# A change to a kernel

A Trainium2 kernel in raw Bass. Each change is traced through the code before it is run; then its result is given, and at the end why.

## The inputs

From the reference program:

~~~python
D_MODEL = 1024
BATCH = 1
SEQ = 256
DEPTH = 2
HEAD_DIM = 64
ROT_DIM = HEAD_DIM // 4
ROPE_THETA = 500000.0
NORM_EPS = 1e-6
Q_BLOCK = 128
D_FF = 2816
NEG_INF = -1e30
A_GROUPS = 4
A_CHUNK = 128
A_WIDTH = A_GROUPS * HEAD_DIM
B_HEADS = 12
B_KV_HEADS = 3
B_WIDTH = B_HEADS * HEAD_DIM
B_KV_WIDTH = B_KV_HEADS * HEAD_DIM
CMP_LEN = 32
CMP_STRIDE = 16
CMP_HIDDEN = 256
SLC_BLOCK = 64
SLC_TOPN = 8
WINDOW = 512
N_BRANCH = 3
FORCE_SCORE = 1e4
C_HEADS = 8
C_WIDTH = C_HEADS * HEAD_DIM
IDX_HEADS = 4
IDX_DIM = 32
IDX_ROT = IDX_DIM // 4
DSA_TOPK = 256
D_HEADS = 8
D_WIDTH = D_HEADS * HEAD_DIM
MOBA_BLOCK = 256
MOBA_TOPK = 3
EVEN_SPLITS = (2 * A_WIDTH, B_WIDTH) + (B_KV_WIDTH,) * 6 + (B_HEADS * N_BRANCH,)
ODD_SPLITS = (C_WIDTH, HEAD_DIM, HEAD_DIM, IDX_HEADS * IDX_DIM, IDX_DIM, IDX_HEADS, D_WIDTH, D_WIDTH, D_WIDTH)
EVEN_IN = sum(EVEN_SPLITS)
ODD_IN = sum(ODD_SPLITS)
MIX_OUT = A_WIDTH + B_WIDTH
N_EVEN = (DEPTH + 1) // 2
N_ODD = DEPTH // 2
DEPTH_2 = 1
def setup_inputs(seed=0):
    out = dict(first_inputs(seed))
    for name, value in second_inputs(seed + 1).items():
        if name != "x":
            out[name + "_2"] = value
    return out
def setup_inputs(seed=0):
    import zlib
    import numpy as np
    out = dict(_drawn_inputs(seed))
    spreads = {}
    factors = {'ev_cmp_pos_k': 4.312,
     'g_mix_2': 3.409,
     'w1_2': 3.445,
     'w2_2': 3.109,
     'a0_2': 3.999,
     'k_k_2': 62.1,
     'k_a_2': 2.902,
     'lnx_g_2': 58.16,
     'lnx_b_2': 40.218,
     'b_rgate_2': 34.49,
     'b_igate_2': 18.587,
     'g_ffn_2': 2.749,
     'b_rg_2': 6.04,
     'b_re_2': 27.786,
     'g_final_2': 28.014,
     'conv_b_2': 7.695,
     'b_ada_f_2': 3.105}
    for name, (base, spread) in spreads.items():
        noise = np.random.default_rng([zlib.crc32(name.encode()), seed]).standard_normal(out[name].shape)
        drawn = base * np.exp(spread * noise) if base else spread * noise
        out[name] = jnp.asarray(drawn.astype(out[name].dtype))
    for name, factor in factors.items():
        out[name] = (out[name] * factor).astype(out[name].dtype)
    return out
~~~

## The kernel

This version passes the check below. Parts that the changes do not touch are left out, as marked.

~~~python
from contextlib import ExitStack
import numpy as np
import concourse.bass as bass
from concourse import mybir
ALU = mybir.AluOpType
ACT = mybir.ActivationFunctionType
F32 = mybir.dt.float32
F32R = mybir.dt.float32r
I32 = mybir.dt.int32
U32 = mybir.dt.uint32
AX = mybir.AxisListType
P = 128
T = 256
D = 1024
NEG = -1e30
RING = 4
SLOT = 2048
def ada_at(tag, u):
    return tag in ("f1_0", "f2_0", "f1_1", "f2_1") and (4 if tag == "f1_0" else 0) < u < 10
SPLIT_TAGS = {a + b for a in ("f1_0", "f2_0", "f1_1", "f2_1") for b in "gud"} | {"evin", "evout", "odin", "odout", "win2", "wout2"}
NAR = 29984
SRING = 5
N_EXP = 32
PAIRS = N_EXP // 2
# ... lines 25 to 31 stand in the diff
def expert_loads():
    o = []
    for i in range(NR + 1):
        for x in range(2):
            if i < NR:
                o.extend([(i, x, j) for j in tiles(i)])
        if i:
            o.extend([(i - 1, 2, j) for j in tiles(i - 1)])
    return o
def slot_order():
    o = []
    ada = [0]
    def units(tag, n):
        for u in range(n):
            o.extend([(tag + "g", u), (tag + "u", u), (tag + "d", u)])
            if ada_at(tag, u) and ada[0] < 32:
                o.append(("ada", ada[0]))
                ada[0] += 1
    units("f1_0", 11)
    o.extend([("evin", g, a) for g in range(5) for a in range(2)])
    o.extend([("cmpk", 0), ("cmpv", 0), ("cmpk", 1), ("cmpv", 1)])
    o.extend([("evout", g) for g in range(4)])
    units("f2_0", 11)
    units("f1_1", 11)
    o.extend([("odin", g, a) for g in range(5) for a in range(2)])
    o.extend([("odout", g) for g in range(4)])
    units("f2_1", 11)
    assert ada[0] == 32
    o.extend([("win2", g) for g in range(18)])
    o.extend([("pb", g) for g in range(2)] + [("pa", g) for g in range(2)])
    o.extend([("wout2", g) for g in range(4)])
    return o
def weight_rows():
    return slot_order() + [("moe" + x, e) for e in range(N_EXP) for x in "abd"] + [("c", 0)]
COLS = [
# ... lines 67 to 85 left out
COFF, NCOL = offsets(COLS)
KOFF, NCON = offsets(CONSTS)
# ... lines 88 to 121 left out
    def wait_ge(self, sem, value):
        if self.seen.get(id(sem), 0) < value:
            self.seen[id(sem)] = value
            self.eng.wait_ge(sem, value)
# ... lines 126 to 135 left out
SPLIT_NORM = {"f1_0": 0, "nm_0": 1, "f2_0": 2, "f1_1": 3, "nm_1": 4, "f2_1": 5, "mix2": 6}
XRES = {"f1_0": 0, "evout": 4, "f2_0": 8, "f1_1": 12, "odout": 16, "f2_1": 20, "wout2": 24, "moe": 28}
def split_tables(order):
    slots = [i for i, k in enumerate(order) if k[0] in SPLIT_TAGS]
    place, before, user, cyc = [], [], {}, 0
    for i in slots:
        cyc = (cyc + 1) % SRING
        if order[i][0] == "win2" and cyc < 2:
            cyc = 2
        if order[i] == ("odout", 0):
            cyc = 2
        if order[i][0] == "wout2":
            cyc = (2, 3, 0, 1)[order[i][1]]
        place.append(cyc)
        before.append(user.get(cyc))
        user[cyc] = len(place) - 1
    return slots, place, before
def build(nc, W, S, K, XI, POS, OUT):
    with ExitStack() as ctx:
        def sb(name, shape, dt=F32):
            return ctx.enter_context(nc.sbuf_tensor(name, shape, dt))
        def signals(names):
            return [ctx.enter_context(nc.semaphore(n)) for n in names.split()]
        order, rows = slot_order(), weight_rows()
        Z = nc.dram_tensor("slot_rows", (2 * T, D), F32, kind="Internal").ap()
        split_slots, split_place, split_before = split_tables(order)
        at = {order[i]: n for n, i in enumerate(split_slots)}
        ring = sb("ring", [P, RING, SLOT])
        with ExitStack() as c2:
            c2.enter_context(nc.sbuf_tensor("CGAP", [P, COFF["sgu_wT"][0]], F32))
            XW = c2.enter_context(nc.sbuf_tensor("XW", [P, 2, 2048], F32R))
            GT = c2.enter_context(nc.sbuf_tensor("GT", [P, 1024], F32R))
            HID = c2.enter_context(nc.sbuf_tensor("HID", [P, 2, 256], F32))
            c2.enter_context(nc.sbuf_tensor("KGAP", [P, NCOL + KOFF["madd0"][0] - COFF["sgu_wT"][0] - 4096 - 1024 - 512], F32))
            RG = c2.enter_context(nc.sbuf_tensor("RG", [P, NCON - KOFF["madd0"][0] + 2048], F32))
# ... lines 171 to 177 stand in the diff
            SENDS = c2.enter_context(nc.sbuf_tensor("SENDS", [P, 2, 1024], F32))
        cols = sb("cols", [P, NCOL])
        cons = sb("cons", [P, NCON])
        SQ = sb("SQ", [P, 8, T])
        XT = sb("XT", [P, 8, T])
        RS = sb("RS", [P, T])
        pos = sb("pos", [P, 2], I32)
        small = sb("small", [P, 512])
        acc = sb("acc", [P, 2, 256])
        with ExitStack() as c2:
            AR = c2.enter_context(nc.sbuf_tensor("AR", [P, NAR], F32))
        with ExitStack() as c2:
            HH = c2.enter_context(nc.sbuf_tensor("HH", [P, 8, T], F32R))
            HL = c2.enter_context(nc.sbuf_tensor("HL", [P, 8, T], F32R))
            AH = c2.enter_context(nc.sbuf_tensor("AH", [P, 4, T], F32R))
            AL = c2.enter_context(nc.sbuf_tensor("AL", [P, 4, T], F32R))
            AF = c2.enter_context(nc.sbuf_tensor("AF", [P, 4, 2, T], F32))
            c2.enter_context(nc.sbuf_tensor("WGAP", [P, NAR - 8192 - SRING * 4096], F32))
            WH = c2.enter_context(nc.sbuf_tensor("WH", [P, SRING, SLOT], F32R))
            WL = c2.enter_context(nc.sbuf_tensor("WL", [P, SRING, SLOT], F32R))
        with ExitStack() as c2:
            c2.enter_context(nc.sbuf_tensor("OGAP", [P, 5120], F32))
            OH = c2.enter_context(nc.sbuf_tensor("OH", [P, 8, T], F32R))
            OL = c2.enter_context(nc.sbuf_tensor("OL", [P, 8, T], F32R))
        with ExitStack() as c2:
            c2.enter_context(nc.sbuf_tensor("MGAP", [P, NAR - 640], F32))
            MK = c2.enter_context(nc.sbuf_tensor("MK", [P, 640], F32R))
        ps = ctx.enter_context(nc.psum_tensor("ps", [P, 8, 512], F32))
        d_pos, d_x, d_x2, d_ones, d_cons, d_cols, d_mats, d_out = signals("d_pos d_x d_x2 d_ones d_cons d_cols d_mats d_out")
        d_ring = signals("d_ring0 d_ring1 d_ring2 d_ring3")
        (v_own,) = signals("v_own")
        a_wh, v_wl, p_raw = signals("a_wh v_wl p_raw")
        (v_w0,) = signals("v_w0")
        a_sq, p_ss, a_rms, v_xn, a_hh, v_hl, v_eps = signals("a_sq p_ss a_rms v_xn a_hh v_hl v_eps")
        v_sq, v_rs, v_gu = signals("v_sq v_rs v_gu")
        p_gu, a_silu, v_mul, a_ah, v_al, p_dn, p_res, v_x = signals("p_gu a_silu v_mul a_ah v_al p_dn p_res v_x")
# ... lines 214 to 233 left out
        p_sx, p_xt, a_xh, v_xl, p_xs, a_xs, v_xs, a_xw = signals("p_sx p_xt a_xh v_xl p_xs a_xs v_xs a_xw")
        p_th, v_rm, a_os, v_os, p_sc = signals("p_th v_rm a_os v_os p_sc")
        d_wa, d_wb, d_wd = (d_x, d_x2, d_pos), (d_ones, d_cons, d_cols), (d_mats, d_ring[0], d_ring[1])
        d_mgu, d_md, d_sent = signals("d_mgu d_md d_sent")
        d_zero, d_back = d_ring[2], d_ring[3]
# ... lines 239 to 255 left out
        def carve(*segs):
            segs = [list(x) for x in segs]
            def get(n):
                for sg_ in segs:
                    if sg_[1] - sg_[0] >= n:
                        sg_[0] += n
                        return AR[:, sg_[0] - n:sg_[0]]
# ... lines 263 to 271 left out
        def place_read(n):
            k = order[split_slots[n]]
            tag, u = k[0], k[1]
            if tag[:-1] in FFNS:
                f = FFNS.index(tag[:-1])
                if tag[-1] in "gu":
                    return p_gu, 22 * f + 2 * u + 2
# ... lines 279 to 303 left out
        def dve_split_part(v, q, n, c):
# ... lines 305 to 310 left out
            elif n == 0:
# ... lines 312 to 320 left out
        TMP = AR[:, 2048:4096].rearrange("p (k t) -> p k t", k=8)
        DG = AR[:, 6144:6656].rearrange("p (n t) -> p n t", n=4)
# ... lines 323 to 331 left out
        def pe_two_norms(pe, q):
            q.wait_ge(v_mod, 32)
            q.wait_ge(v_sq, 20)
            for k in range(8):
                q.wait_ge(a_sq, 24 + k // 2 + 1)
                for th in range(2):
                    m = pe.matmul(ps[:, 6 + th, 0:2], SQ[:, k, th * 128:(th + 1) * 128], on2[:, k, :], start=k == 0, stop=k == 7)
# ... lines 339 to 348 left out
        def act_two_norms(act, q, x, shift):
            act.activation(warm, epsc, ACT.Sqrt)
            for i in range(4):
                q.wait_ge(*x(i))
                act.activation(SQ[:, 2 * i:2 * i + 2, :], XT[:, 2 * i:2 * i + 2, :], ACT.Square).then_inc(*q.up(a_sq))
# ... lines 354 to 362 left out
            for i in range(4):
                q.wait_ge(v_xn, i + 1)
                for k in (2 * i, 2 * i + 1):
                    ins = act.activation(SQ[:, k, :], SQ[:, k, :], ACT.Identity, bias=shift[:, k:k + 1])
                ins.then_inc(*q.up(a_sh))
                q.wait_ge(a_sh, i + 1)
                act.activation(HH[:, 2 * i:2 * i + 2, :], SQ[:, 2 * i:2 * i + 2, :], ACT.Copy).then_inc(*q.up(a_hh))
# ... lines 370 to 373 left out
        def dve_two_norms(v, q):
# ... lines 375 to 386 left out
            for i in range(5):
                if i < 4:
                    q.wait_ge(a_sq, 28 + i + 1)
                    q.wait_ge(p_row, 1)
                    v.tensor_tensor(SQ[:, 2 * i:2 * i + 2, :], TMP[:, 2 * i:2 * i + 2, :], ps[:, 5, 0:T].unsqueeze(1).broadcast_to([P, 2, T]), ALU.mult).then_inc(*q.up(v_xn))
                if i:
                    j = 2 * i - 2
                    q.wait_ge(a_hh, 4 * SPLIT_NORM["mix2"] + i)
                    v.tensor_tensor(HL[:, j:j + 2, :], SQ[:, j:j + 2, :], HH[:, j:j + 2, :].bitcast(F32), ALU.subtract).then_inc(*q.up(v_hl))
# ... lines 396 to 398 left out
        def pe_last_norm(pe, q):
            q.wait_ge(a_os, SENT + 2 * (NR - SENT))
            q.wait_ge(v_os, SENT + 2 * (NR - SENT))
            for k in range(8):
                q.wait_ge(a_sq, 36 + k // 2 + 1)
                for th in range(2):
                    m = pe.matmul(ps[:, 6 + th, 0:1], SQ[:, k, th * 128:(th + 1) * 128], KC("ones", 0, 1), start=k == 0, stop=k == 7)
# ... lines 406 to 408 left out
        def act_last_norm(act, q, x, gain, shift):
            act.activation(warm, epsc, ACT.Sqrt)
            for i in range(4):
                q.wait_ge(*x(i))
                act.activation(SQ[:, 2 * i:2 * i + 2, :], XT[:, 2 * i:2 * i + 2, :], ACT.Square).then_inc(*q.up(a_sq))
            q.wait_ge(p_ss, 9)
            act.activation(r1, ps[:, 6:8, 0:1].rearrange("p b n -> p (b n)"), ACT.Sqrt, scale=1.0 / D, bias=epsc).then_inc(*q.up(a_rms))
            for i in range(4):
                for k in (2 * i, 2 * i + 1):
                    ins = act.activation(SQ[:, k, :], XT[:, k, :], ACT.Copy, scale=gain[:, k:k + 1])
                ins.then_inc(*q.up(a_sq))
            for i in range(4):
                q.wait_ge(v_xn, 4 + i + 1)
                for k in (2 * i, 2 * i + 1):
                    ins = act.activation(SQ[:, k, :], SQ[:, k, :], ACT.Identity, bias=shift[:, k:k + 1])
                ins.then_inc(*q.up(a_sh))
        def dve_last_norm(v, q):
# ... lines 426 to 429 left out
            for i in range(4):
                q.wait_ge(a_sq, 40 + i + 1)
                q.wait_ge(p_row, 3)
                x = SQ[:, 2 * i:2 * i + 2, :]
# ... lines 434 to 439 left out
        def pe_late_norm(pe, q, tag, columns=False):
            q.wait_ge(*((d_ones, 16) if tag == "f1_0" else (d_cons, 16)))
            q.wait_ge(v_sq, 3 * LATE[tag] + 3)
            if columns:
                for th in range(2):
                    m = pe.matmul(ps[:, 7, th:th + 1], SQ[:, 0, th * 128:th * 128 + 128], KC("ones", 0, 1), start=True, stop=True)
            else:
                m = pe.matmul(ps[:, 7, 0:T], KC("ones"), SQ[:, 0, :], start=True, stop=True)
            m.then_inc(*q.up(p_ss))
        def act_late_norm(act, q, tag, x, gain, before=(), between=(), columns=False):
# ... lines 450 to 457 left out
            for i in range(4):
                act.activation(SQ[:, 2 * i:2 * i + 2, :], XT[:, 2 * i:2 * i + 2, :], ACT.Square).then_inc(*q.up(a_sq))
# ... lines 460 to 468 left out
        def act_first_norm(act, q):
# ... lines 470 to 479 left out
            for i in range(4):
                act.activation(SQ[:, 2 * i:2 * i + 2, :], XT[:, 2 * i:2 * i + 2, :], ACT.Square).then_inc(*q.up(a_sq))
# ... lines 482 to 494 left out
        def dve_late_norm(v, q, tag, before=(), between=(), columns=False):
# ... lines 496 to 498 left out
            for w in (4, 2, 1):
                q.own()
                v.tensor_tensor(SQ[:, 0:w, :], SQ[:, 0:w, :], SQ[:, w:2 * w, :], ALU.add).then_inc(*q.up(v_sq))
# ... lines 502 to 512 left out
        def unit_splits(tag, u, j):
# ... lines 514 to 516 left out
            elif u == 10:
                ns = () if j else (s + 3,) if tag == "f2_1" else (s + 4,)
            elif (tag, u) in ada_of or tag != "f1_0":
# ... lines 520 to 523 left out
        def pe_units(pe, q, tag, gu_bank, out_bank):
# ... lines 525 to 542 left out
            if tag == "f1_0":
# ... lines 544 to 551 left out
                for j in range(2):
# ... lines 553 to 555 left out
                    m.then_inc(*q.up(p_gu))
                down(0, 0)
            for u in range(tag == "f1_0", n):
                g_at, u_at = at[(tag + "g", u)], at[(tag + "u", u)]
                for j in range(2):
# ... lines 561 to 576 left out
                    m.then_inc(*q.up(p_gu))
# ... lines 578 to 617 left out
        def dve_first_unit(v, q):
            for i in range(2):
                q.wait_ge(p_gu, i + 1)
# ... lines 621 to 633 left out
        def dve_units(v, q, tag):
            n, h0, d0 = 11, half0(tag), down0(tag)
            for i in range(2 * (tag == "f1_0"), 2 * n):
# ... lines 637 to 639 left out
                q.wait_ge(p_gu, h0 + i + 1)
# ... lines 641 to 661 left out
        CR = SQ[:, 4:8, :].rearrange("p k t -> p (k t)")
        drop = (SQ[:, 0:4, :].rearrange("p k t -> p (k t)"), AR[:, 8192:9216])
# ... lines 664 to 691 left out
        def dve_tables(v, q):
# ... lines 693 to 707 left out
            c2 = float(np.float32(np.round((2 * np.pi - c1) * 2 ** 20) / 2 ** 20))
            c3 = float(2 * np.pi - c1 - c2)
            for c in (c1, c2, c3):
# ... lines 711 to 853 left out
        SB = SQ[:, :, :].rearrange("p (a b) t -> p a (b t)", a=2)
# ... lines 855 to 1048 left out
        kct = [AR[:, o:o + T] for o in [RB + 18432 + i * T for i in range(5)] + [RB + 9728]]
# ... lines 1050 to 1052 left out
        QN = AR[:, RB + 8192:RB + 9728].rearrange("p (n t) -> p n t", n=12)
# ... lines 1054 to 1056 left out
        eTmp = AR[:, RB + 18432:RB + 19008]
        kv2 = SQ[:, 0:6, :].rearrange("p k t -> p (k t)").rearrange("p (a w h c d) -> p a w h c d", a=2, w=2, h=3, c=2)
# ... lines 1059 to 1400 left out
        oTmp = AR[:, 4096 + 4680:RB]
        IT = SQ[0:64, 0:3, :].rearrange("p k t -> p (k t)").rearrange("p (n t) -> p n t", n=6)
        wk = acc.rearrange("p a n -> p (a n)")[:, 0:384]
        rl = SQ[:, 3:7, :].rearrange("p k t -> p (k t)")
# ... lines 1405 to 1461 left out
        def pe_odd(pe, q):
            q.wait_ge(v_z, 9)
            pe_proj_tile(pe, q, "odin", 8)
            def free(q, i):
# ... lines 1466 to 1469 left out
                elif i == 0:
                    q.wait_ge(v_z, 10)
                elif i == 1:
                    copied(q, 16)
                elif i == 2:
# ... lines 1475 to 1580 left out
        F0 = AR[:, RB + SRING * SLOT:RB + SRING * SLOT + 4096]
# ... lines 1582 to 1596 left out
        CU = SQ[:, 0:4, :]
        PP = xm[:, 4:8, :]
        Rr, Kr, Vr = RKV[:, 0:4, :], RKV[:, 4:8, :], RKV[:, 8:12, :]
        KKn = AR[:, 2048:3072].rearrange("p (c t) -> p c t", c=4)
        PPe, mid, emid = small[:, 472:476], small[:, 476:484].rearrange("p (c j) -> p c j", j=2), small[:, 484:488]
        TM = {nm: x.rearrange("p c t -> p (c t)").rearrange("p (j c t) -> p j c t", j=2, c=4)
              for nm, x in zip("bkav", (LW, xm[:, 0:4, :], xm[:, 4:8, :], SQ[:, 0:4, :]))}
# ... lines 1604 to 1607 left out
        TT2 = [x.rearrange("p c t -> p (c t)").rearrange("p (i t) -> p i t", i=8) for x in (Rr, SQ[:, 4:8, :])]
# ... lines 1609 to 1634 left out
        def pe_win2(pe, q):
            for g in range(18):
# ... lines 1637 to 1640 left out
                elif g - 4 < 8:
# ... lines 1642 to 1700 left out
        def dve_win2(v, q):
            n0 = at[("win2", 0)]
            for g in range(18):
# ... lines 1704 to 1752 left out
                if g == 14:
                    q.own()
                    v.tensor_tensor(DX[:, :, 1:T], SQ[:, :, 0:T - 1], SQ[:, :, 1:T], ALU.subtract).then_inc(*q.up(v_own))
                    v.tensor_scalar(DX[:, :, 0:1], SQ[:, :, 0:1], -1.0, None, ALU.mult).then_inc(*q.up(v_own))
# ... lines 1757 to 1762 left out
        def lora_mix(v, q, n):
            q.own()
            for k in range(8):
                v.scalar_tensor_tensor(out=MIXES[n][:, k, :], in0=DX[:, k, :], scalar=C("mu_wag", 8 * n + k, 8 * n + k + 1), in1=SQ[:, k, :],
# ... lines 1767 to 1787 left out
        def pe_second(pe, q):
# ... lines 1789 to 1821 left out
            for c2, way in ((0, 0), (0, 1), (2, 0), (2, 1)):
                for c in (c2, c2 + 1):
# ... lines 1824 to 2145 left out
                q.wait_ge(a_mh, n + 1)
                v.tensor_tensor(OL[:, c, :], MG[:, c, :], OH[:, c, :].bitcast(F32), ALU.subtract).then_inc(*q.up(v_ml))
                dve_split_part(v, q, 179, n)
        get = carve((8192, RB), (15136, 15648))
        LG = get(2 * 36).rearrange("p (a n) -> p a n", a=2)
        st8 = get(8 * 2).rearrange("p (n a) -> p n a", a=2)
        L8, G8, W8 = [get(16).rearrange("p (a n) -> p a n", a=2) for _ in range(3)]
        le = LG[:, :, 4:36].rearrange("p a (g e) -> p a g e", g=4)
        lg = LG[:, :, 0:4]
        eg = get(8).rearrange("p (a g) -> p a g", a=2)
        gm1 = get(8).rearrange("p (a g) -> p a g", a=2)
        EW = get(80).rearrange("p (a n) -> p a n", a=2)
        EL_ = EW[:, :, 0:32].rearrange("p a (g e) -> p a g e", g=4)
        ELf = EW[:, :, 0:32]
        WKf = get(80).rearrange("p (a n) -> p a n", a=2)
        M8 = get(32).rearrange("p (a n) -> p a n", a=2)
        sel2 = get(64).rearrange("p (a n) -> p a n", a=2)
        CB = get(128)
        PB = get(128).rearrange("p (a n) -> p a n", a=4)
        t1 = get(64).rearrange("p (a n) -> p a n", a=2)
        ne, oe, oc = get(32), get(32), get(32)
        cmp, tmp = [get(256).rearrange("p (k e) -> p k e", k=8) for _ in range(2)]
        fv, fn, fs, fe = [get(8) for _ in range(4)]
        ST, EN = get(40), get(40)
        sid, sok, idv, M, zrow, zno = [get(20) for _ in range(6)]
        zidx = get(20).bitcast(U32)
        ints = get(48).bitcast(I32)
        wrow = get(24)
        wrows = get(24).bitcast(U32)
        warm3 = small[:, 491:492]
        slot1 = RG[:, 0:512]
        moreth = RG[:, 512:768].rearrange("p (k e) -> p k e", k=8)
        experts = RG[:, 768:800]
        kvec = RG[:, 800:808]
        pcol = RG[:, 808:809]
# ... lines 2181 to 2190 stand in the diff
        XS = AR[:, RB:RB + 8 * 576].rearrange("p (k s) -> p k s", k=8)
        ZB = [AR[:, o:o + SLOT].rearrange("p (a d) -> p a d", a=2) for o in (4096, 6144)]
        zeros = S12
        XWR = (AR[:, 14112:15136].rearrange("p (k s) -> p k s", k=8), XWR1)
        HT = acc.rearrange("p b (c s) -> p b c s", c=2)
        U0, D0 = 88, 84
        row0 = rows.index(("moea", 0))
        loads = expert_loads()
        zeroed, back = [16 * sum(1 for s in range(len(order)) if s % RING == b) for b in (2, 3)]
        wout_ring = [split_slots[at[("wout2", g)]] for g in range(4)]
        base, end = PB[:, 2, :], PB[:, 3, :]
        def pool_tables(pool, q):
            q.wait_ge(v_ml, 4)
            q.wait_ge(p_raw, 8)
            pool.memset(zeros, 0.0).then_inc(*q.up(g_mr))
            pool.iota(slot1, [[1, 512]], base=1, channel_multiplier=0, allow_small_or_imprecise_dtypes=True)
            pool.iota(moreth, [[1, 8], [0, 32]], base=0, channel_multiplier=0, allow_small_or_imprecise_dtypes=True)
            pool.iota(experts, [[1, 32]], base=0, channel_multiplier=0, allow_small_or_imprecise_dtypes=True)
            pool.iota(kvec, [[1, 8]], base=0, channel_multiplier=0, allow_small_or_imprecise_dtypes=True)
            pool.iota(wrow0, [[0, 8], [128, 3]], base=128 * row0, channel_multiplier=1, allow_small_or_imprecise_dtypes=True)
            pool.iota(pcol, [[0, 1]], base=0, channel_multiplier=1, allow_small_or_imprecise_dtypes=True).then_inc(*q.up(g_mr))
            q.wait_ge(p_pr, 12)
            pool.memset(XS[:, :, 512:576], 0.0).then_inc(*q.up(g_mr))
        shift2 = MOD[:, 24:32]
        wsh = acc.rearrange("p b n -> p (b n)")[:, 0:288].rearrange("p (k n) -> p k n", k=8)
        lgc = acc.rearrange("p b n -> p (b n)")[:, 288:324]
        SX = HID.rearrange("p b n -> p (b n)")
        def dve_shift(v, q):
            v.tensor_tensor(wsh, C("wre").rearrange("p (k n) -> p k n", k=8), shift2.unsqueeze(2).broadcast_to([P, 8, 36]), ALU.mult).then_inc(*q.up(v_lc))
        def pe_shift(pe, q):
            q.wait_ge(v_lc, 1)
            q.wait_ge(v_ml, 4)
            for k in range(8):
                m = pe.matmul(ps[:, 7, 64:100], KC("ones"), wsh[:, k, :], start=k == 0, stop=k == 7)
            m.then_inc(*q.up(p_lc))
        def dve_shift_row(v, q):
            q.wait_ge(p_lc, 1)
            v.tensor_tensor(lgc, ps[:, 7, 64:100], C("bre"), ALU.add).then_inc(*q.up(v_lc))
        def pe_pair(pe, q, p):
            q.wait_ge(a_xg, p + 1)
            q.wait_ge(v_lc, 2)
            q.wait_ge(v_x, 24 + p + 1)
            for th in range(2):
                for k in (2 * p, 2 * p + 1):
                    m = pe.matmul(ps[:, 4 + th, 0:36], SQ[:, k, th * 128:(th + 1) * 128], C("wre", 36 * k, 36 * k + 36), start=k == 0, stop=k == 7)
# ... lines 2236 to 2245 left out
        def pe_turn_pair(pe, q, p):
            for th in range(2):
                for kk in range(2):
                    w = 2 * th + kk
                    m = pe.transpose(ps[:, p, w * 128:(w + 1) * 128], SQ[:, 2 * p + kk, th * 128:(th + 1) * 128], ident)
            m.then_inc(*q.up(p_xt))
        def act_pair(act, q, p):
            q.wait_ge(*xr("wout2")(p))
            for k in (2 * p, 2 * p + 1):
                ins = act.activation(SQ[:, k, :], XT[:, k, :], ACT.Copy, scale=gm[:, 8 + k:9 + k])
# ... lines 2256 to 2259 left out
        def pe_routing(pe, q):
# ... lines 2261 to 2281 left out
            for k in range(8):
                if k == 6:
                    q.wait_ge(a_xs, 1)
                elif k == 7:
# ... lines 2286 to 2294 left out
        def pe_rows(pe, q):
            for n, dg in enumerate((SD, CD)):
                q.wait_ge(v_mr, 9 + n)
                pe.matmul(ps[:, n, :], KC("ones"), dg.rearrange("p s a n -> p (s a n)"), start=True, stop=True).then_inc(*q.up(p_mr))
        def act_routing(act, q):
# ... lines 2300 to 2303 left out
            for n in range(4):
                g, th = divmod(n, 2)
                q.wait_ge(p_xt, 2 * g + 2)
# ... lines 2307 to 2322 left out
        def dve_routing(v, q):
# ... lines 2324 to 2346 left out
                ins = v.max(M8[:, a, 0:8], EW[:, a, :])
            ins.then_inc(*q.up(v_own))
            q.own()
            v.tensor_copy(M8[:, :, 8:10], M8[:, :, 0:2]).then_inc(*q.up(v_own))
            q.own()
            for a in range(2):
                ins = v.match_replace(WKf[:, a, :], M8[:, a, 8:16], EW[:, a, :], -3e38)
            ins.then_inc(*q.up(v_own))
            q.own()
            v.tensor_scalar(sel2, WKf[:, :, 0:32], -2e38, None, ALU.is_lt).then_inc(*q.up(v_mr))
            for n in range(4):
                g, th = divmod(n, 2)
                q.wait_ge(a_xh, 2 * g + 2)
                lo_, hi_ = [XK[:, h, th, g * 512:g * 512 + 512].rearrange("p (b n) -> p b n", b=2) for h in (1, 0)]
                v.scalar_tensor_tensor(out=lo_, in0=ps[:, 2 * g:2 * g + 2, th * 256:th * 256 + 256], scalar=RC[:, th:th + 1], in1=hi_.bitcast(F32),
                                       op0=ALU.mult, op1=ALU.subtract).then_inc(*q.up(v_xl))
            q.wait_ge(p_mr, 3)
            v.memset(base[:, 0:1], 0.0)
            v.tensor_copy(PB[:, 0:2], ps[:, 6, 128:192].rearrange("p (a n) -> p a n", a=2))
            v.tensor_copy(PB[:, 2:4].rearrange("p a n -> p (a n)")[:, 1:64], ps[:, 6, 193:256]).then_inc(*q.up(v_mr))
            q.own()
            v.tensor_tensor(t1, PB[:, 0:2, :], sel2, ALU.mult).then_inc(*q.up(v_own))
            q.own()
            v.tensor_reduce(st8[:, 4, :], t1, AX.X, ALU.max).then_inc(*q.up(v_own))
            v.tensor_reduce(st8[:, 5, :], t1, AX.X, ALU.add).then_inc(*q.up(v_own))
            q.own()
            v.tensor_tensor(st8[:, 5, :], st8[:, 5, :], st8[:, 4, :], ALU.subtract).then_inc(*q.up(v_own))
            q.own()
            q.wait_ge(g_mr, 2)
            for a in range(2):
                v.tensor_scalar(g0[:, a, :], slot1, st8[:, 5, a:a + 1], None, ALU.is_equal).then_inc(*q.up(v_own))
                q.own()
                v.scalar_tensor_tensor(out=Gv[:, a, :], in0=slot1, scalar=st8[:, 4, a:a + 1], in1=g0[:, a, :], op0=ALU.is_equal, op1=ALU.add).then_inc(*q.up(v_mr))
            v.tensor_copy(ints[:, 0:32], base).then_inc(*q.up(v_mr))
# ... lines 2381 to 2387 stand in the diff
                v.tensor_scalar(XS[:, k, 0:512], ps[:, XS_BANKS[k], :], shift2[:, k:k + 1], None, ALU.add).then_inc(*q.up(v_xs))
            sorted_odd(1)
            v.tensor_tensor(t1, t1, st8[:, 4, :].unsqueeze(2).broadcast_to([P, 2, 32]), ALU.is_equal).then_inc(*q.up(v_own))
            sorted_odd(3)
            q.wait_ge(a_mr, 2)
            v.tensor_reduce(st8[:, 1, :], eg, AX.X, ALU.add).then_inc(*q.up(v_own))
            q.own()
            v.reciprocal(st8[:, 1, :], st8[:, 1, :]).then_inc(*q.up(v_own))
            q.wait_ge(a_mr, 3)
            v.tensor_tensor(ELf, ELf, sel2, ALU.mult).then_inc(*q.up(v_own))
            sorted_odd(5)
            q.own()
            v.tensor_reduce(st8[:, 2, :], ELf, AX.X, ALU.add).then_inc(*q.up(v_own))
            q.own()
            v.reciprocal(st8[:, 2, :], st8[:, 2, :]).then_inc(*q.up(v_own))
            q.own()
            v.tensor_tensor(st8[:, 2, :], st8[:, 2, :], st8[:, 1, :], ALU.mult).then_inc(*q.up(v_own))
            q.own()
            v.tensor_tensor(ELf, ELf, st8[:, 2, :].unsqueeze(2).broadcast_to([P, 2, 32]), ALU.mult).then_inc(*q.up(v_own))
            sorted_odd(7)
            q.own()
            v.tensor_tensor(t1, t1, ELf, ALU.mult).then_inc(*q.up(v_own))
            q.own()
            v.tensor_reduce(st8[:, 6, :], t1, AX.X, ALU.add).then_inc(*q.up(v_own))
            v.tensor_tensor(ELf, ELf, t1, ALU.subtract).then_inc(*q.up(v_own))
            q.own()
            v.tensor_reduce(st8[:, 7, :], ELf, AX.X, ALU.add).then_inc(*q.up(v_own))
            q.own()
            v.tensor_tensor(CD, ident.unsqueeze(1).unsqueeze(1).broadcast_to([P, 2, 2, 128]), st8[:, 6:8, :].unsqueeze(3).broadcast_to([P, 2, 2, 128]), ALU.mult).then_inc(*q.up(v_mr))
            dve_more(v, q)
        def dve_more(v, q):
            v.tensor_tensor(ne, end, base, ALU.subtract).then_inc(*q.up(v_own))
            v.tensor_copy(ST[:, 0:32], base).then_inc(*q.up(v_own))
            v.tensor_copy(EN[:, 0:32], end).then_inc(*q.up(v_own))
# ... lines 2422 to 2426 left out
            q.own()
            v.tensor_tensor_scan(oc, KC("ones", 0, 32), oe, 0.0, ALU.mult, ALU.add).then_inc(*q.up(v_own))
            q.own()
            v.tensor_tensor(cmp, moreth, oc.unsqueeze(1).broadcast_to([P, 8, 32]), ALU.is_ge).then_inc(*q.up(v_own))
            q.own()
            v.tensor_reduce(fv, cmp, AX.X, ALU.add).then_inc(*q.up(v_own))
            v.tensor_tensor(tmp, cmp, oe.unsqueeze(1).broadcast_to([P, 8, 32]), ALU.mult).then_inc(*q.up(v_own))
            q.own()
            v.tensor_scalar(ints[:, 40:48], fv, float(N_EXP - 1), None, ALU.min).then_inc(*q.up(v_own))
            v.tensor_reduce(fs, tmp, AX.X, ALU.add).then_inc(*q.up(v_own))
            v.tensor_tensor(cmp, cmp, ne.unsqueeze(1).broadcast_to([P, 8, 32]), ALU.mult).then_inc(*q.up(v_own))
            q.own()
            v.tensor_reduce(fn, cmp, AX.X, ALU.add).then_inc(*q.up(v_own))
            v.tensor_tensor(fs, kvec, fs, ALU.subtract).then_inc(*q.up(v_own))
            v.tensor_tensor(tmp, experts.unsqueeze(1).broadcast_to([P, 8, 32]), fv.unsqueeze(2).broadcast_to([P, 8, 32]), ALU.is_equal).then_inc(*q.up(v_own))
            q.own()
            v.scalar_tensor_tensor(out=fs, in0=fs, scalar=64.0, in1=fn, op0=ALU.mult, op1=ALU.add).then_inc(*q.up(v_own))
            v.tensor_tensor(tmp, tmp, end.unsqueeze(1).broadcast_to([P, 8, 32]), ALU.mult).then_inc(*q.up(v_own))
            q.own()
            v.tensor_scalar(ST[:, 32:40], fs, 64.0, 512.0, ALU.add, ALU.min).then_inc(*q.up(v_own))
            v.tensor_reduce(EN[:, 32:40], tmp, AX.X, ALU.add).then_inc(*q.up(v_own))
            q.own()
            v.scalar_tensor_tensor(out=wrow.rearrange("p (k x) -> p k x", x=3), in0=fv.unsqueeze(2).broadcast_to([P, 8, 3]), scalar=384.0, in1=wrow0,
                                   op0=ALU.mult, op1=ALU.add).then_inc(*q.up(v_own))
            q.own()
            v.tensor_copy(wrows, wrow).then_inc(*q.up(v_own))
            v.tensor_copy(ints[:, 32:40], ST[:, 32:40]).then_inc(*q.up(v_mr))
            for h in range(2):
                s = slice(64 * h, 64 * h + 64)
                st, en = [x[s].rearrange("p (r j) -> p r j", j=2)[:, :, h] for x in (ST, EN)]
                v.tensor_scalar(sid[s], st, 64.0 * h, pcol[s], ALU.subtract, ALU.add).then_inc(*q.up(v_own))
                q.own()
                v.tensor_tensor(sok[s], sid[s], en, ALU.is_lt).then_inc(*q.up(v_own))
                q.own()
                v.scalar_tensor_tensor(out=idv[s], in0=sid[s], scalar=1.0, in1=sok[s], op0=ALU.add, op1=ALU.mult).then_inc(*q.up(v_own))
# ... lines 2462 to 2467 stand in the diff
            return AR[:, o:o + SLOT]
        def landed(i, x):
            sem = (d_wa, d_wb, d_wd)[x][i % 3]
            before = 16 * ((sum(1 for s in range(len(order)) if s % RING == d_ring.index(sem))) if sem in d_ring else 1)
            if ROUNDS[i] >= PAIRS:
                more = 16 * sum(len(tiles(u)) for u in range(i + 1) if ROUNDS[u] >= PAIRS)
                return (d_md, more) if x == 2 else (d_mgu, 2 * more)
            return sem, before + 16 * sum(2 for u in range(i % 3, i + 1, 3) if ROUNDS[u] < PAIRS)
        def read(i, x):
            return (p_dn, D0 + 2 * i + 2) if x == 2 else (p_gu, U0 + 2 * i + x + 1)
        def place_free(q, m):
            if m >= WSLOTS:
# ... lines 2480 to 2485 stand in the diff
                q.wait_ge(p_raw, 8)
                if m >= 3:
                    q.wait_ge(v_ml, 4)
        def weights(q, i, x):
            q.wait_ge(*landed(i, x))
            return [place(loads.index((i, x, j))) for j in tiles(i)]
        def act_tokens(act, q, i, k0, k1):
            r = ROUNDS[i]
            if i == 0:
                q.wait_ge(a_xs, k1 // 2)
                q.wait_ge(v_xs, k1 // 2)
            elif i >= 2:
                q.wait_ge(p_gu, U0 + 2 * (i - 2) + 2)
            q.wait_ge(v_mr, 7 if r < PAIRS else 11)
            q.wait_ge(g_mr, 3)
            for j in tiles(i):
                s = act.value_load(ints[0:1, 2 * r + j:2 * r + j + 1], min_val=0, max_val=512)
                ins = act.activation(XWR[i % 2][:, k0:k1, 64 * j:64 * j + 64], XS[:, k0:k1, bass.ds(s, 64)], ACT.Copy)
            ins.then_inc(*q.up(a_xw))
        def pe_gate_up(pe, q, i, half):
            if half == 0:
                if i == 0:
                    q.wait_ge(a_xs, 4)
                elif i == 1:
                    q.wait_ge(v_xs, 4)
                else:
                    q.wait_ge(v_mul, U0 + i - 1)
            q.wait_ge(a_xw, i + 2 if i else half + 1)
            w = weights(q, i, half)
            for k in range(4 * half, 4 * half + 4):
                for j in tiles(i):
                    m = pe.matmul(ps[64 * j:64 * j + 64, 4 + i % 2, :], XWR[i % 2][:, k, 64 * j:64 * j + 64], w[j][:, (k % 4) * 512:(k % 4) * 512 + 512],
                                  start=k == 0, stop=k == 7, skip_group_check=True)
            m.then_inc(*q.up(p_gu))
        def out_read(q, i, n):
            if i < SENT:
                q.wait_ge((a_os, v_os)[n], i + 1)
            else:
                q.wait_ge(a_os, SENT + 2 * (i - SENT) + n + 1)
                q.wait_ge(v_os, SENT + 2 * (i - SENT) + n + 1)
        def turned(i):
            return 4 if i == NR - 1 else 6
        def pe_turn_hidden(pe, q, i):
            q.wait_ge(v_mul, U0 + i + 1)
# ... lines 2530 to 2534 left out
        def pe_down(pe, q, i):
            q.wait_ge(a_ah, U0 + i + 1)
# ... lines 2537 to 2545 left out
        def pe_back(pe, q, i):
            q.wait_ge(v_rm, SENT + 2 * (i - SENT) + 1)
            q.wait_ge(a_mr, 5)
            for c in range(8):
                for h in range(2):
                    q.wait_ge((a_os, v_os)[h], SENT + 2 * (i - SENT) + c // 4 + 1)
                    m = pe.matmul(half_bank(0, c), OHL[:, h, c * 128:(c + 1) * 128], RT[:, i % 2, :], start=i == SENT and h == 0 and c % 2 == 0,
# ... lines 2553 to 2557 left out
        def pe_tokens(pe, q):
            for a in range(2):
                q.wait_ge(v_mr, 12 + a)
                for c in range(8):
                    pe.matmul(half_bank(0, c)[:, 128 * a:128 * a + 128], ZB[0][:, a, c * 128:(c + 1) * 128], ident, start=False, stop=False, skip_group_check=True)
        def pe_experts(pe, q):
# ... lines 2564 to 2566 left out
            for i in range(1, NR):
                pe_gate_up(pe, q, i, 0)
                pe_turn_hidden(pe, q, i - 1)
                if i - 2 >= SENT:
# ... lines 2571 to 2578 left out
        def act_expert_out(act, q, i):
            if i < SENT:
# ... lines 2581 to 2586 left out
            q.wait_ge(v_rm, SENT + 2 * (i - SENT) + 2)
            if i == SENT:
                q.wait_ge(d_sent, 16 * SENT)
            else:
                q.wait_ge(p_sc, i - SENT)
# ... lines 2592 to 2594 left out
        def act_experts(act, q):
            for i in range(NR + 2):
# ... lines 2597 to 2606 left out
                if i < NR:
                    q.wait_ge(p_gu, U0 + 2 * i + 2)
# ... lines 2609 to 2611 left out
                if i == NR:
                    for a in range(2):
                        q.wait_ge(d_back, back + 32)
                        act.activation(ZB[0][:, a, :], ZB[0][:, a, :], ACT.Copy, scale=st8[:, 6, a:a + 1]).then_inc(*q.up(a_mr))
                if i == 0:
                    q.wait_ge(d_zero, zeroed + 16)
                    for n, x in enumerate((S12, C12)):
                        q.wait_ge(p_mr, 4 + n)
                        act.activation(x, ps[:, n, :], ACT.Copy).then_inc(*q.up(a_mr))
        def dve_expert_out(v, q, i):
            if i < SENT:
# ... lines 2623 to 2628 left out
            for n in range(2):
                q.wait_ge(a_os, SENT + 2 * (i - SENT) + n + 1)
# ... lines 2631 to 2633 left out
        def dve_round(v, q, i):
# ... lines 2635 to 2637 left out
            v.tensor_scalar(EQ, S12, idv[:, r:r + 1], None, ALU.is_equal).then_inc(*q.up(v_own))
            q.own()
            if i < SENT:
                v.tensor_tensor_reduce(out=EQ, in0=EQ, in1=slot1, scale=1.0, scalar=0.0, op0=ALU.mult, op1=ALU.add, accum_out=zrow[:, i:i + 1]).then_inc(*q.up(v_own))
                q.own()
                v.tensor_scalar(zno[:, i:i + 1], zrow[:, i:i + 1], 0.0, 4096.0, ALU.is_equal, ALU.mult).then_inc(*q.up(v_own))
                q.own()
                v.scalar_tensor_tensor(out=zidx[:, i:i + 1], in0=zno[:, i:i + 1], scalar=-1.0, in1=zrow[:, i:i + 1], op0=ALU.add, op1=ALU.add).then_inc(*q.up(v_rm))
                return
            if i >= SENT + 2:
                q.wait_ge(p_sc, i - SENT - 1)
            v.tensor_tensor(RT[:, i % 2, :], EQ[:, 0:256], EQ[:, 256:512], ALU.add).then_inc(*q.up(v_rm))
            q.wait_ge(a_mr, 5)
            q.own()
            v.tensor_tensor_reduce(out=EQ, in0=EQ, in1=C12, scale=1.0, scalar=0.0, op0=ALU.mult, op1=ALU.add, accum_out=M[:, r:r + 1]).then_inc(*q.up(v_rm))
        def dve_experts(v, q):
            for i in range(NR + 2):
                if i >= 2:
                    dve_expert_out(v, q, i - 2)
                if i == NR:
                    for a in range(2):
                        q.wait_ge(a_mr, 6 + a)
                        v.scalar_tensor_tensor(out=ZB[0][:, a, :], in0=ZB[1][:, a, :], scalar=st8[:, 7, a:a + 1], in1=ZB[0][:, a, :], op0=ALU.mult, op1=ALU.add).then_inc(*q.up(v_mr))
                if i == 0:
                    q.wait_ge(a_silu, U0 + 1)
                    v.tensor_tensor(HID[:, 0, :], HID[:, 0, :], ps[:, 4, 256:512], ALU.mult).then_inc(*q.up(v_mul))
                    dve_round(v, q, 0)
                elif i < NR:
                    dve_round(v, q, i)
                    q.wait_ge(a_silu, U0 + i + 1)
                    v.tensor_tensor(HID[:, i % 2, :], HID[:, i % 2, :], ps[:, 4 + i % 2, 256:512], ALU.mult).then_inc(*q.up(v_mul))
        def sync_experts(sp_, q):
            for m, (i, x, j) in enumerate(loads):
                r = ROUNDS[i]
                if r < PAIRS:
                    place_free(q, m)
                    if i >= 3:
                        q.wait_ge(*read(i - 3, x))
                    sp_.dma_start(place(m), W[row0 + 3 * (2 * r + j) + x]).then_inc((d_wa, d_wb, d_wd)[x][i % 3], 16)
                if m == 4:
                    q.wait_ge(g_mr, 1)
                    sp_.dma_start(Z.rearrange("(p a) (b d) -> p (a b) d", p=P, b=2), zeros.unsqueeze(1).broadcast_to([P, 8, 512])).then_inc(d_zero, 16)
            q.wait_ge(p_gu, U0 + 2 * (SENT + 1) + 1)
            q.wait_ge(d_sent, 16 * SENT)
            for c in range(2):
                sp_.dma_start(ZB[c], Z[c * T:(c + 1) * T].rearrange("(a p) d -> p a d", a=2)).then_inc(d_back, 16)
        def pool_experts(pool, q):
            q.wait_ge(v_mr, 11)
            for t in range(NR + 1):
                if 2 <= t < SENT + 2:
                    i = t - 2
                    q.wait_ge(v_rm, i + 1)
                    q.wait_ge(a_os, i + 1)
                    q.wait_ge(v_os, i + 1)
                    if i:
                        q.wait_ge(d_sent, 16 * i)
                    else:
                        q.wait_ge(d_zero, zeroed + 16)
                    pool.indirect_dma_start(Z, bass.IndirectOffsetOnAxis(zidx[:, i:i + 1], 0), SENDS[:, i % 2, :], None,
                                            bounds_check=2 * T - 1, oob_is_err=False).then_inc(d_sent, 16)
                for m, (i, x, j) in enumerate(loads):
                    k = 2 * (ROUNDS[i] - PAIRS) + j
                    if k >= 0 and loads[m - WSLOTS][0] + (loads[m - WSLOTS][1] == 2) == t:
                        place_free(q, m)
                        pool.indirect_dma_start(place(m), None, W.rearrange("r p n -> (r p) n"), bass.IndirectOffsetOnAxis(wrows[:, 3 * k + x:3 * k + x + 1], 0),
                                                bounds_check=len(rows) * P - 1, oob_is_err=False).then_inc(d_md if x == 2 else d_mgu, 16)
        def xr(tag):
            return lambda i: (v_x, XRES[tag] + i + 1)
        def tail(tag):
            s = at[(tag + "d", 10)]
            return (s + 3,) if tag == "f2_0" else (s + 3, s + 4, s + 5)
        def none(b):
            return ()
        def tensor_program(pe):
            q = Line(pe)
            pe_units(pe, q, "f1_0", none, none)
            q.wait_ge(v_mod, 5)
            pe_proj_tok(pe, q, "evin", lambda b: [xr("f1_0")(b)], pe_even_early(pe, q), 10)
            pe_even(pe, q)
            pe_proj_out(pe, q, 0, eO, (v_fin, 6))
# ... lines 2718 to 2772 left out
        def vector_program(v):
# ... lines 2774 to 2779 left out
            for w in (4, 2, 1):
                q.own()
                v.tensor_tensor(SQ[:, 0:w, :], SQ[:, 0:w, :], SQ[:, w:2 * w, :], ALU.add).then_inc(*q.up(v_sq))
# ... lines 2783 to 2854 left out
        def sync_program(sp_):
# ... lines 2856 to 2867 left out
            for n in range(4):
                q.wait_ge(a_sh, 4 + n + 1)
                sp_.dma_start(OUT[:, 2 * n:2 * n + 2, :], SQ[:, 2 * n:2 * n + 2, :]).then_inc(d_out, 16)
            q.wait_ge(d_out, 128)
        block = ctx.enter_context(nc.Block())
# ... lines 2873 to 2877 left out
def pack_weights(i):
# ... lines 2879 to 2918 left out
    for gi in range(m.shape[1] // 256):
        out[("ada", gi)] = m[:, 256 * gi:256 * gi + 256].T.reshape(2, P, D).transpose(1, 0, 2).reshape(P, SLOT)
    out[("c", 0)] = np.concatenate([np.broadcast_to(i["c_2"][0].reshape(1, D), (P, D)), np.zeros((P, SLOT - D), np.float32)], 1)
# ... lines 2922 to 2924 left out
    for e in range(N_EXP):
        gu = np.stack([i["w1e_2"][0][e].reshape(8, P, 256), i["w3e_2"][0][e].reshape(8, P, 256)], 2).reshape(8, P, 512)
        for x, k in (("a", 0), ("b", 4)):
            out[("moe" + x, e)] = gu[k:k + 4].transpose(1, 0, 2).reshape(P, SLOT)
        out[("moed", e)] = kcols(i["w2e_2"][0][e])
    rows = weight_rows()
    W = np.empty((len(rows), P, SLOT), np.float32)
# ... lines 2932 to 2996 left out
~~~

## The check

Each version is built for the chip and then run in the instruction-level simulator with its race detector on. The run must end, and the outputs must be finite and agree with the reference within bounds. A version can fail by a data race, a semaphore race, a deadlock, NaN or inf, wrong values, a read of memory that it has not written, or a refusal by the build. The simulator fills memory that was never written with NaN and refuses most reads of bytes that still belong to an earlier tile.

## Change 1, to the kernel above

~~~diff
--- before.py
+++ after.py
@@ -25,7 +25,7 @@
 MORE = 7
 ROUNDS = (0, 1, 2, 3, 16, 4, 5, 6, 17, 7, 8, 9, 18, 10, 11, 12, 19, 13, 14, 15)
 NR = len(ROUNDS)
-WSLOTS = 15
+WSLOTS = 16
 SENT = 17
 def tiles(i):
     return (0, 1) if ROUNDS[i] != 19 else (0,)
@@ -171,7 +171,7 @@
         with ExitStack() as c2:
             c2.enter_context(nc.sbuf_tensor("CGAP2", [P, COFF["sgu_wT"][0]], F32))
             XWR1 = c2.enter_context(nc.sbuf_tensor("XWR1", [P, 8, 128], F32))
-            c2.enter_context(nc.sbuf_tensor("XGAP", [P, 1024], F32))
+            XREST = c2.enter_context(nc.sbuf_tensor("XREST", [P, 1024], F32))
             OHL = c2.enter_context(nc.sbuf_tensor("OHL", [P, 2, 1024], F32R))
         with ExitStack() as c2:
             c2.enter_context(nc.sbuf_tensor("CGAP3", [P, COFF["sgu_wT"][0] + 2048], F32))
@@ -2181,10 +2181,10 @@
         wrow0 = RG[:, 812:836].rearrange("p (k x) -> p k x", x=3)
         g0 = RG[:, 1024:2048].rearrange("p (a n) -> p a n", a=2)
         S12 = RG[:, 2048:2560]
-        C12 = RG[:, 2560:3072]
-        EQ = RG[:, 3072:3584]
-        SD = RG[:, 3584:4096].rearrange("p (s a n) -> p s a n", s=2, a=2)
-        CD = RG[:, 4096:4608].rearrange("p (s a n) -> p s a n", s=2, a=2)
+        C12 = XREST[:, 0:512]
+        EQ = RG[:, 1024:1536]
+        SD = S12.rearrange("p (s a n) -> p s a n", s=2, a=2)
+        CD = C12.rearrange("p (s a n) -> p s a n", s=2, a=2)
         Gv = GT.rearrange("p (a n) -> p a n", a=2)
         RT = GT.rearrange("p (b n) -> p b n", b=4)
         XK = XW.rearrange("p h (a d) -> p h a d", a=2)
@@ -2381,7 +2381,7 @@
             v.tensor_tensor(ELf, ELf, M8[:, :, 0:1].broadcast_to([P, 2, 32]), ALU.subtract).then_inc(*q.up(v_own))
             q.own()
             v.tensor_scalar(ELf, ELf, -200.0, None, ALU.max).then_inc(*q.up(v_mr))
-            q.wait_ge(p_xt, 4)
+            q.wait_ge(d_zero, zeroed + 16)
             v.tensor_tensor(SD, ident.unsqueeze(1).unsqueeze(1).broadcast_to([P, 2, 2, 128]), st8[:, 4:6, :].unsqueeze(3).broadcast_to([P, 2, 2, 128]), ALU.mult).then_inc(*q.up(v_mr))
             def sorted_odd(k):
                 q.wait_ge(p_xs, k + 1)
@@ -2462,6 +2462,8 @@
             q.own()
         def place(m):
             s = m % WSLOTS
+            if s == 15:
+                return SQ[:, :, :].rearrange("p k t -> p (k t)")
             if s in (2, 5, 6, 7):
                 return ring[:, wout_ring[(2, 5, 6, 7).index(s)] % RING, :]
             o = {0: 17696, 1: 27936, 3: 0, 4: 2048, 8: 23840, 9: 25888, 10: 15648, 11: 19744, 12: 21792, 13: 4096, 14: 6144}[s]
@@ -2480,6 +2482,8 @@
                 q.wait_ge(*read(*loads[m - WSLOTS][:2]))
             elif m in (2, 5, 6, 7):
                 q.wait_ge(v_wl, at[("wout2", (2, 5, 6, 7).index(m))] + 1)
+            elif m == 15:
+                q.wait_ge(p_xt, 4)
             elif m >= 8:
                 q.wait_ge(p_pr, (9, 10, 10, 11, 12, 12, 12)[m - 8])
             else:
~~~

### Trace

1. The diff, in order.
 - WSLOTS goes from 15 to 16, which shifts every `m % WSLOTS` and `m - WSLOTS`.
 - XGAP becomes the named F32 tensor XREST, same size.
 - C12 moves from RG to XREST[0:512]; EQ moves to RG[1024:1536], inside g0; SD now aliases S12 (also `zeros`); CD aliases C12.
 - Before writing SD, the DVE waits on d_zero instead of p_xt 4.
 - `place` sends slot 15 to SQ.
 - `place_free` gives m == 15 the wait p_xt 4.

2. Layout. `cols`, `cons` and `SQ` are adjacent. RG starts at about cons + KOFF["madd0"] and has NCON - KOFF["madd0"] + 2048 columns, so its last 2048 columns are SQ to within a few columns (8·256 = 2048). The old CD ended at RG 4608, so the cons part, X, is at least 2560 columns. Does anything still named in RG reach SQ, which is now a weight slot? The highest is S12, ending at 2560 ≤ X. C12, EQ, SD and CD, the names above it, have all moved. SQ is clear of RG names.

3. EQ over g0. g0 is written and read by the DVE in `dve_routing`, as in1 of the Gv instructions. EQ is first written in `dve_round(0)`, after many `q.own()` waits on the same engine. The iota tables end at column 836 (wrow0), and slot1 occupies 0:512. EQ at 1024:1536 touches neither them nor S12 at 2048. Closed.

4. S12, zeros and SD share bytes. Pool memsets zeros (g_mr 1); SP waits for g_mr 1 and starts the DMA to Z, incrementing d_zero by 16. The DVE now waits for `zeroed + 16`, the full count of ring loads on that semaphore plus this DMA. The Trainium skill's DMA page says that only the full count means a DMA is done, and this wait asks for it, so SD cannot overwrite zeros still being read. PE then reads SD in `pe_rows` and increments p_mr to 4. ACT writes S12 after p_mr 4 and its own d_zero wait. The order is closed.

5. Can that new DVE wait deadlock? SP reaches the zero DMA at m == 4 after `place_free` for m = 0..4: p_raw 8, v_wl for wout2 slot 0 at m = 2, v_ml 4 for m = 3 and 4. v_wl and v_ml come from splits that precede routing on the DVE, and g_mr 1 needs only v_ml 4 and p_raw 8. None needs SD. The printed cycle test is clean.

6. Did the removed p_xt 4 wait guard anything else on the DVE? Before this point the DVE has waited for a_xh 2g+2, up to 4, in the lo_ loop, and ACT waits for p_xt 2g+2 = 4 before its n = 2 and 3 work. Thus p_xt 4 is already implied, and SD no longer lies in SQ.

7. XREST's other names. XW starts at the same column as XWR1. XWR1 is XW[:,0,0:1024], XREST is XW[:,0,1024:2048], OHL and SENDS are XW[:,1,:]. XREST is therefore XK[:,0,1,:], the high part of tokens 128..255. Its readers are the PE gather matmuls and the DVE lo_ subtraction. CD is written after `sorted_odd(7)`, which waits for p_xs 8, the last of eight gather chunks. The lo_ reads are earlier on the DVE. ACT writes C12 after p_mr 5, when PE has read CD, and DVE reads C12 after a_mr 5. XWR[1] writes stay in the first 1024 columns, and SENDS begins at 2048. No overlap.

8. Operands. CD and SD are F32 views with 512 contiguous columns, matching the F32 ones operand; `ps[:, n, :]` is one bank. Both tensors are in SBUF, legal for PE, ACT and DVE.

9. Load numbering. Round 0 takes m = 0..3, round 1 4..9, round 2 10..15, then six a block; i = 16 has one tile, giving 94..97; i = 17 is 98..102, 18 is 103..108, 19 is 109..114, the last downs 115 and 116. Slot 15 serves m = 15, 31, 47, 63, 79, 95, 111. The tuple of seven for m >= 8 covers 8..14, and m == 15 is tested before it, so no index runs off. The dictionary lacks 15, but `place` returns earlier.

10. First write to SQ, m = 15 = (1, 2, 1), by SP after p_xt 4. Readers are `pe_pair` and `pe_turn_pair`. The turn has no wait of its own for SQ, while `pe_pair` has a_xg, so turn(3) has to follow pair(3); the skill's tensor page says matmuls complete in program order. The p_xt 4 increment thus covers both. The call sites and lines 2236 to 2245 are left out. SP stalled at m = 15 has already issued the zero DMA and loads 0..14, so PE can reach p_xt 4.

11. Later use of SQ. m = 111 is (19, 1, 0), read by `pe_gate_up(19, 1)`. `act_last_norm` writes SQ only after `q.wait_ge(*x(i))`, the MoE residual, which follows the last down projections. No printed line uses SQ in between.

12. Reuse, middle trips. m = 22 (round 4, Pool) replaces load 6 = (1, 1, 0), so t = 1; m = 24 replaces 8 = (0, 2, 0), also t = 1. m = 46 replaces 30 = (5, 1, 0), t = 5; m = 95 replaces 79 = (13, 1, 1), t = 13; m = 102 replaces 86 = (13, 2, 0), t = 14. Does Pool block on a send needing a load it has yet to issue? At t it sends t-2, while the loads serve rounds t+1 to t+3. No cycle.

13. Shared Pool semaphores. `landed` asks for 64 on d_mgu at round 4; round 8's gate loads, m = 46..49, wait for round 5 gates or round 4 downs, after PE has met 64. d_md: m = 56 replaces 40 = (7, 0, 0), after down 4. The counts cannot be filled early. SP's semaphores keep the `read(i - 3, x)` wait.

14. Weighing. The riskiest new access is load 15 into SQ, closed by `q.wait_ge(p_xt, 4)` and PE order; next is CD over the gather's input, closed by the p_xs 8 wait in `sorted_odd(7)`. Residual risk lies in omitted lines that might read SQ later. The forecast is a pass.

Verdict before the run: it passes the check (chance of passing: 85 in 100).

### Result

The version failed with a data race.

~~~text
RaceCondition: Single-core race (core 0)
WRITE(AR) without proper synchronization with prior op READ(AR) which is PE instruction #10300, but this WRITE is only synchronized with PE instructions through #10281. The current op is SDMA packets on HWDGE queue of SP (qSPDynamicHW) engines 0,1,2,3,4,5,6,7,8,9,10,11,12,13,14,15 (#326 on engine 0).
Prior Instruction I-11238 :  PE Matmult wait:S[d_x2]>=176 out=[dt.float32@ps_set+2560:[[4096, 64], [1, 512]]] in=[dt.float32@AR_set+4096:[[29984, 128], [1, 512]], dt.float32@XWR1_set:[[1024, 128], [1, 64]]] start_tensor_calc=True stop_tensor_calc=False tile_size=(128, 64) tile_position=(0, 0) 
Current Instruction I-19093 :  SP DMACopy wait:S[d_sent]>=272 out=[dt.float32@AR_set+4096:[[29984, 128], [1024, 2], [1, 1024]]] in=[dt.float32@slot_rows_set:[[1024, 128], [131072, 2], [1, 1024]]] queue=qSPDynamicHW mode=Copy oob_is_err=True cce_op=AluOpType.bypass single_packet=False ant_dge_precooked=True  update:S[d_ring3]+=16
~~~

## Trying a fix

The current op is the SP copy of Z into ZB[0], AR 4096 to 6143. The prior read, PE #10300, takes weights at AR 4096, tokens from XWR1 and writes bank 5 (2560 / 512) after d_x2 176: `landed(19, 0)` is 16 + 5 * 32. It is the gate of round 19. The copy waits for `U0 + 2 * (SENT + 1) + 1`, round 18's gate, and that covers PE only through #10281. With 15 slots, AR 4096 and 6144 (slots 13 and 14) last held loads 103 and 104, round 18's gate. `WSLOTS = 16` makes them 109 and 110, round 19's gate. With `ZB` where it is, the repair must order both copies after that gate; moving the SP wait does so without moving any buffer, and covers ZB[1], where the same slip lies.

~~~diff
--- before.py
+++ after.py
@@ -2682,5 +2682,5 @@
                     q.wait_ge(g_mr, 1)
                     sp_.dma_start(Z.rearrange("(p a) (b d) -> p (a b) d", p=P, b=2), zeros.unsqueeze(1).broadcast_to([P, 8, 512])).then_inc(d_zero, 16)
-            q.wait_ge(p_gu, U0 + 2 * (SENT + 1) + 1)
+            q.wait_ge(*read(NR - 1, 0))
             q.wait_ge(d_sent, 16 * SENT)
             for c in range(2):
~~~

`read(NR - 1, 0)` is p_gu at U0 + 39, given once PE has finished every matmul on loads 109 and 110, so both copies follow the last reads. No cycle appears: SP has issued all its loads, and ACT and DVE reach their use of d_back only at i == NR, after both halves of round 19. What remains is a fault hidden behind this one, such as an omitted reader in the last norm, with SQ or slots 3 and 4 now used late. Chance of passing: 90 in 100.

The patched version passed the check.

The run confirms that waiting for `read(NR - 1, 0)`, count 127, clears the race and deadlocks nothing; no chip run was made. It cures the fault: the count is that of the last read of slots 13 and 14, and no later one. Placing `ZB` over slots whose last load is read earlier is another place to mend. "Round 19's gate" and "round 18's gate" are inexact: `gu[k:k + 4]` packs gate and up weights, so these loads hold k = 0 to 3 of both.

## Why change 1 failed

The rule, from the code and the Trainium skill's architecture page, is that engines are ordered only by semaphores. Before the change the fixed wait, 88 + 36 + 1 = 125, was exactly the count at which the last loads in slots 13 and 14 had been read; nothing in `place` or `place_free` ties `ZB` to those slots. A chip could overwrite weights before they are read; not run.

The trace in hindsight. Step 9 numbered the loads correctly, "19 is 109..114" included, but reduced modulo 16 only for the new slot 15. 109 % 16 = 13 and 110 % 16 = 14 were never taken. Step 12 then traced replacement only between one load and the next, as if loads were the sole users of the slots. No step visited `ZB = [... for o in (4096, 6144)]`, which names the columns of `13: 4096, 14: 6144` in `place`, nor the constant wait before `sp_.dma_start(ZB[c], ...)`. The trace never asked whether a wait outside `place_free` depends on WSLOTS.

Step 7 looked for the last readers of the bytes of `XREST`, and step 11 for the reader of load 111 and the next writer of `SQ`. The same question, asked of slots 13 and 14, would have reached the failure. Step 14 ranked load 15 into `SQ` as the riskiest access and left the residual risk in omitted lines, while the failing wait is printed. Step 5 also cites a "printed cycle test" that the document does not show; its argument rests only on the waits it lists.

To carry over. When a slot count used in `m % WSLOTS` changes, recompute the last tenant of every slot whose bytes another name takes over afterwards, and compare its reader's semaphore count with the fixed wait that guards the takeover.
